# A change to a kernel

A Trainium2 kernel in raw Bass. Each change is traced through the code before it is run; then its result is given, and at the end why.

## The inputs

From the reference program:

~~~python
D_MODEL = 1024
BATCH = 1
SEQ = 512
DEPTH = 2
DEC_BATCH = 8
DEC_SEQ = 1
PAST_LEN = 256
PAGE_SIZE = 128
N_MIXERS = 2
N_HEADS = 16
HEAD_DIM = 64
N_KV = 4
GROUP = N_HEADS // N_KV
Q_DIM = N_HEADS * HEAD_DIM
KV_DIM = N_KV * HEAD_DIM
ROT_DIM = HEAD_DIM // 4
ROPE_THETA = 500000.0
D_FF = 2816
BLOCK = 64
N_SEL = 8
WINDOW = 512
CMP_HIDDEN = 128
FORCE = 1.0e4
N_IDX = 8
IDX_DIM = 64
DSA_TOPK = 256
Q_BLOCK = 128
NSA_COLS = Q_DIM + 6 * KV_DIM + 3 * N_HEADS
DSA_COLS = Q_DIM + 2 * KV_DIM + N_IDX * IDX_DIM + IDX_DIM + N_IDX
RMS_EPS = 1e-6
NEG = -1e30
kernel_name = 'nsa_dsa_macaron_hybrid_step'
_drawn_inputs = setup_inputs
def setup_inputs(seed: int = 0) -> dict:
    key = jax.random.key(seed)
    ks = jax.random.split(key, 20)
    n_a = len(range(0, DEPTH, N_MIXERS))
    n_b = len(range(1, DEPTH, N_MIXERS))
    n_pages = PAST_LEN // PAGE_SIZE
    n_used = DEC_BATCH * n_pages
    n_pool = n_used + n_used // 4
    win_buf = min(WINDOW, PAST_LEN)
    f32 = jnp.float32
    nrm = lambda k, shape, sc: jax.random.normal(k, shape, f32) * sc
    page_table = jax.random.permutation(ks[7], n_pool)[:n_used].reshape(DEC_BATCH, n_pages).astype(jnp.int32)
    return {
        'x_prompt': nrm(ks[0], (BATCH, SEQ, D_MODEL), 1.0),
        'x_sample': nrm(ks[1], (DEC_BATCH, DEC_SEQ, D_MODEL), 1.0),
        'cache_nsa_cmp': nrm(ks[2], (n_a, n_pool, PAGE_SIZE, 2, N_KV, HEAD_DIM), 1.0),
        'cache_nsa_slc': nrm(ks[3], (n_a, n_pool, PAGE_SIZE, 2, N_KV, HEAD_DIM), 1.0),
        'state_nsa_win': nrm(ks[4], (n_a, DEC_BATCH, win_buf, 2, N_KV, HEAD_DIM), 1.0),
        'cache_dsa_kv': nrm(ks[5], (n_b, n_pool, PAGE_SIZE, 2, N_KV, HEAD_DIM), 1.0),
        'cache_dsa_idx': nrm(ks[6], (n_b, n_pool, PAGE_SIZE, IDX_DIM), 1.0),
        'page_table': page_table,
        'norm_g': 1.0 + nrm(ks[8], (DEPTH, 3, D_MODEL), 0.01),
        'w_ffn_in': nrm(ks[9], (DEPTH, 2, D_MODEL, 2 * D_FF), D_MODEL ** -0.5),
        'w_ffn_out': nrm(ks[10], (DEPTH, 2, D_FF, D_MODEL), D_FF ** -0.5),
        'w_nsa_in': nrm(ks[11], (n_a, D_MODEL, NSA_COLS), D_MODEL ** -0.5),
        'w_nsa_out': nrm(ks[12], (n_a, Q_DIM, D_MODEL), Q_DIM ** -0.5),
        'nsa_cmp_pos': nrm(ks[13], (n_a, BLOCK, 2, HEAD_DIM), 0.1),
        'nsa_cmp_w1': nrm(ks[14], (n_a, 2, BLOCK, HEAD_DIM, CMP_HIDDEN), (BLOCK * HEAD_DIM) ** -0.5),
        'nsa_cmp_w2': nrm(ks[15], (n_a, 2, CMP_HIDDEN, HEAD_DIM), CMP_HIDDEN ** -0.5),
        'w_dsa_in': nrm(ks[16], (n_b, D_MODEL, DSA_COLS), D_MODEL ** -0.5),
        'w_dsa_out': nrm(ks[17], (n_b, Q_DIM, D_MODEL), Q_DIM ** -0.5),
        'final_norm_g': 1.0 + nrm(ks[18], (D_MODEL,), 0.01),
    }
def setup_inputs(seed=0):
    import zlib
    import numpy as np
    out = dict(_drawn_inputs(seed))
    spreads = {}
    factors = {}
    for name, (base, spread) in spreads.items():
        noise = np.random.default_rng([zlib.crc32(name.encode()), seed]).standard_normal(out[name].shape)
        drawn = base * np.exp(spread * noise) if base else spread * noise
        out[name] = jnp.asarray(drawn.astype(out[name].dtype))
    for name, factor in factors.items():
        out[name] = (out[name] * factor).astype(out[name].dtype)
    return out
~~~

## The kernel

This version passes the check below. Parts that the changes do not touch are left out, as marked.

~~~python
from contextlib import ExitStack
import concourse.bass as bass
from concourse import mybir
F32 = mybir.dt.float32
FR = mybir.dt.float32r
BF16 = mybir.dt.bfloat16
I32 = mybir.dt.int32
ACT = mybir.ActivationFunctionType
ALU = mybir.AluOpType
AX = mybir.AxisListType
ds = bass.ds
P = 128
D = 1024
KC = D // P
TP = 512
TS = 8
T = TP + TS
TH = T // 2
NT = 5
DFF = 2816
FH = DFF // P // 2
HEADS = 16
HD = 64
KV = 4
# ... lines 25 to 27 left out
NEG = -1e30
# ... lines 29 to 36 left out
    def add(self, name, count, src, cols, per=2):
        self.regions.append((name, self.total, count, src, cols, per))
        self.total += count
# ... lines 40 to 43 left out
        self.nc, self.sig, self.stream, self.const, self.c_const = nc, sig, Stream(), const, consts
# ... lines 45 to 56 left out
        self.ident, self.causal_f, self.ones, self.cos = views["ident"], views["causal_f"], views["ones"], views["cos"]
        self.sin, self.cadd, self.c01, self.hsel = views["sin"], views["cadd"], views["c01"], views["hsel"]
# ... lines 59 to 68 left out
        self.row_copied, self.y_done, self.stored = sem("row_copied"), sem("y_done"), sem("stored")
        self.start_squared, self.start_added = sem("start_squared"), sem("start_added")
        self.landed = [self.landed0, self.landed1]
# ... lines 72 to 117 left out
    for _ in range(count):
# ... lines 119 to 140 left out
    layer, which = n // 2, n % 2
    w_in = e.w_ffn_in[layer, which].rearrange("(k p) n -> p k n", p=P)
    w_out = e.w_ffn_out[layer, which].rearrange("(f p) n -> p f n", p=P)
    for half in range(2):
        def src_in(pair, side, at, half=half):
            return w_in[:, :, ds(at(pair * P + (side * DFF + half * FH * P)), P)]
        def src_out(pair, side, at, half=half):
# ... lines 148 to 157 left out
        def sb(name, shape, dt=F32):
            return ctx.enter_context(nc.sbuf_tensor(f"{name}_{n}", shape, dt))
# ... lines 160 to 353 left out
        self.sem, self.base = sem, 0
    def wait(self, eng, n):
        eng.wait_ge(self.sem, n + self.base)
class Chain:
    def __init__(self, eng, mark):
        self.eng, self.mark, self.n = eng, mark, 0
    def __call__(self, ins):
        ins.then_inc(self.mark.sem, 1)
        self.n += 1
        self.mark.wait(self.eng, self.n)
# ... lines 364 to 372 left out
def projection(e, name, norm, z, groups, cols):
# ... lines 374 to 377 left out
    with ExitStack() as ctx:
# ... lines 379 to 381 left out
        banks = [ctx.enter_context(nc.psum_tensor(f"{name}_z_ps{t}", [P, 512], F32)) for t in range(NT)]
# ... lines 383 to 385 left out
        z_ready, z_act, z_dve, pads = e.sig("z_ready", "z_read_act", "z_read_dve", "h_padded")
        packed, low_added = e.sig("h_packed", "z_low_added")
# ... lines 388 to 456 left out
        def out_of(g, t):
            rows = slice(0, TS if t == NT - 1 else P)
            if isinstance(g, int) and g < 2:
                return z[rows, t, g * 512:(g + 1) * 512].rearrange("p (g a d) -> p a g d", g=4, a=2)
            return z[rows, t, ds(g * 512, 512)]
# ... lines 462 to 465 left out
        def in_of(g, t, first=0):
            rows = slice(first, first + TS) if t == NT - 1 else slice(0, P)
            if isinstance(g, int) and g < 2:
                return banks[t][rows, :].rearrange("p (a g d) -> p a g d", g=4, a=2)
            return banks[t][rows, :]
        @block.scalar
        def _(act):
            def evacuate(g, t):
                if t == NT - 1:
                    act.wait_ge(e.unit_used, g * 4 + (u0 + 4))
                    if isinstance(g, int) and g == 0:
                        pads.wait(act, 2)
                    else:
                        low_added.wait(act, g)
                    act.activation(out_of(g, t), in_of(g, t), ACT.Copy, scale=e.rs_col[0:TS, t:t + 1])
                    act.activation(low_of(g), in_of(g, t, LOW - TP), ACT.Copy, scale=e.rs_col[0:TS, t:t + 1])\
                       .then_inc(z_act.sem, 1)
                    return
                z_ready.wait(act, g * 4 + (t + 1))
                act.activation(out_of(g, t), in_of(g, t), ACT.Copy, scale=e.rs_col[:, t:t + 1]).then_inc(z_act.sem, 1)
# ... lines 486 to 508 left out
        def _(dve):
            def evacuate(g, t):
                z_ready.wait(dve, g * 4 + (t + 1))
                dve.tensor_scalar(out_of(g, t), in_of(g, t), e.rs_col[:, t:t + 1], None, ALU.mult)\
                   .then_inc(z_dve.sem, 1)
# ... lines 514 to 554 left out
def split_hi4(e, act, base, g, side):
    slot = (base + side) % 2
    act.wait_ge(e.landed[slot], g * 32 + 16 * ((base + side) // 2 + 1))
    act.wait_ge(e.unit_used, g * 4 + (base + side - 1))
    act.activation(e.w_hi[slot][:, 0:1024], e.w_stage[slot][:, 0:1024], ACT.Copy).then_inc(e.hi_done, 1)
# ... lines 560 to 563 left out
                      e.w_hi[slot][:, 0:1024].bitcast(F32), ALU.subtract).then_inc(e.lo_done, 1)
# ... lines 565 to 573 stand in the diff
    chain(eng.tensor_tensor(v[:, :, :, 8:16], tc[:, :, :, 8:16], ts_[:, :, :, 0:8], ALU.add))
def turn_stage(e, name, z, jobs, q_parts, k_parts, stores):
# ... lines 576 to 578 left out
    with ExitStack() as ctx:
        t_c = [ctx.enter_context(nc.sbuf_tensor(f"{name}_rope{i}", [P, NT * 16 * n], F32))
               for i, n in enumerate((HEADS, HEADS, KV, KV))]
        ps = [ctx.enter_context(nc.psum_tensor(f"{name}_turn_ps{i}", [P, 512], F32)) for i in range(6)]
        q_rot, k_rot, turned, read_act, read_dve = e.sig("q_rotated", "k_rotated", "qk_turned", "turn_read_act",
# ... lines 584 to 586 left out
        def _(pe):
            for i, (src, _, _, need) in enumerate(jobs):
                if i >= 3:
                    (read_act if (i - 3) % 2 else read_dve).wait(pe, (i - 3) // 2 + 1)
                if need == "k":
                    k_rot.wait(pe, k_steps)
# ... lines 593 to 600 left out
        def copy_out(eng, i, copy, read):
            _, dst, scale, _ = jobs[i]
# ... lines 603 to 605 left out
            for at in range(0, P, n):
                copy(dst[at:at + n, 0:TP], ps[b][0:n, :], scale)
                ins = copy(dst[at:at + n, TP:T], ps[b + 1][0:n, 0:TS], scale)
# ... lines 609 to 628 left out
        def _(sp):
            k_rot.wait(sp, k_steps)
# ... lines 631 to 633 left out
    for s, n in ((q_rot, q_steps), (k_rot, k_steps), (turned, len(jobs)), (read_act, len(jobs) // 2),
                 (read_dve, (len(jobs) + 1) // 2)):
        s.base += n
# ... lines 637 to 643 stand in the diff
    M = 4 * S
    PT = 2560
    with ExitStack() as ctx:
        def sb(n, shape, dt=F32):
            return ctx.enter_context(nc.sbuf_tensor(f"{name}_{n}", shape, dt))
# ... lines 649 to 688 left out
        def _(pe):
            def scores(m):
                i, b, p = m % 4, m // 4 % nb, m // (4 * nb)
                width, bank = (i + 1) * P, s_ps[m % 2]
# ... lines 693 to 769 left out
        def _(act):
            def exp(m):
                i = m % 4
                for par in range(2):
# ... lines 774 to 776 left out
                    act.activation(probs[i][par][:, :], s_ps[m % 2][:, par, 0:(i + 1) * P], ACT.Exp,
                                   bias=neg_max[:, i, par:par + 1], accum_out=sums[:, i, par:par + 1]).then_inc(p_ready.sem, 1)
            def copy(s):
                t_ready.wait(act, 6 * s + 2)
                if s >= 2:
                    pv_done.wait(act, s - 1)
                for par in range(2):
                    ins = act.activation(pt_of(s, 1, par), t_ps[1][:, par * 256:(par + 1) * 256].rearrange("p (k n) -> p k n", n=P),
                                         ACT.Copy)
                ins.then_inc(act_copied.sem, 1)
# ... lines 787 to 804 left out
        def _(dve):
# ... lines 806 to 815 left out
            def copy(m):
                s, i = m // 4, m % 4
                if i == 0 and s >= 2:
                    pv_done.wait(dve, s - 1)
                for g, pars in groups_of(i):
                    t_ready.wait(dve, 6 * s + g + 1)
                    if i == 0:
                        dst = bass.AP(probs_t[s % 2], 0, [[PT, P], [2048, 2], [1, P]])
                    else:
                        dst = pt_of(s, i, pars[0])
                    k = len(pars) * (i + 1)
                    dve.tensor_copy(dst, t_ps[g % 2][:, 0:k * P].rearrange("p (k n) -> p k n", n=P)).then_inc(dve_copied.sem, 1)
# ... lines 828 to 834 left out
            for m in range(M + 1):
                s, i = m // 4, m % 4
                if m < M:
# ... lines 838 to 843 stand in the diff
                    output((s - 1) // nb - 1)
# ... lines 845 to 920 left out
def compress(e, z, kc_t, vc_prompt, vc_sample):
    nc = e.nc
    NB, PB = 41, 8
    PAIRS = 32
    LG, W1_SLOTS = 8, 4
    UNITS = 2 * PAIRS // LG
    with ExitStack() as ctx:
        def sb(n, shape, dt=F32):
            return ctx.enter_context(nc.sbuf_tensor(f"cmp_{n}", shape, dt))
        def psb(n, shape=(P, 512)):
            return ctx.enter_context(nc.psum_tensor(f"cmp_{n}", list(shape), F32))
        kt = sb("kt", [P, 2, KV, NB, PAIRS])
# ... lines 933 to 936 left out
        bias = sb("bias", [P, 2])
# ... lines 938 to 976 left out
        def spread(eng, n, copy):
            turned.wait(eng, n + 1)
            done, bank = (odd_done if n % 2 else even_done), t_ps[n % 4]
            for par in range(2):
                for a in range(2):
# ... lines 982 to 995 left out
                    ins = copy(dst, src)
# ... lines 997 to 1008 left out
        def _(pe):
            pos_in.wait(pe, 48)
            for n in range(TURNS):
# ... lines 1012 to 1021 left out
                else:
                    col = 1024 + (n - 18) * P
# ... lines 1024 to 1028 left out
            for u in range(UNITS):
                w1_in[u % W1_SLOTS].wait(pe, 16 * (u // W1_SLOTS + 1))
                c = u // (UNITS // 2)
                for l in range(LG):
                    pair = u % (UNITS // 2) * LG + l
# ... lines 1034 to 1063 left out
        def sb(n, shape, dt=F32):
            return ctx.enter_context(nc.sbuf_tensor(f"ca_{n}", shape, dt))
# ... lines 1066 to 1155 left out
def sample_loads(e, sp, rows, rows_of, landed, table=None):
# ... lines 1157 to 1164 left out
def sample_attention(e, name, sb_, rows, landed, kt_new, v_new, gate_w, first, bias=None, prefetch=None):
    nc = e.nc
    with ExitStack() as ctx:
        def sb(n, shape, dt=F32):
            return ctx.enter_context(nc.sbuf_tensor(f"{name}_{n}", shape, dt))
        def psb(n):
            return ctx.enter_context(nc.psum_tensor(f"{name}_{n}", [P, 512], F32))
        kt = sb("kt", [P, 2, 2, 257])
# ... lines 1173 to 1261 left out
def sample_compressed(e, sb_, kc_t, vc_sample, gate_w):
    nc = e.nc
    with ExitStack() as ctx:
# ... lines 1265 to 1267 left out
        s_ps, t_ps, o_ps = (ctx.enter_context(nc.psum_tensor(f"sc_{n}", [P, 512], F32)) for n in ("s_ps", "t_ps", "o_ps"))
# ... lines 1269 to 1325 left out
def nsa(e):
    nc = e.nc
    with ExitStack() as mix:
        def sb(n, shape, dt=F32, ctx=mix):
            return ctx.enter_context(nc.sbuf_tensor(f"nsa_{n}", shape, dt))
# ... lines 1331 to 1357 left out
        ot, att = sb("ot", [P, 8, T]), mix.enter_context(ExitStack())
# ... lines 1359 to 1361 left out
        qt, v_bd = sb("qt", [P, 8, T], ctx=att), sb("v_bd", [P, HEADS, HD], ctx=att)
# ... lines 1363 to 1385 left out
        rows = [z[:, i // 3, i % 3 * 512:(i % 3 + 1) * 512] for i in range(15)] + [last_rows]
        landed = [e.sig(*[f"sample_{n}_landed{i}" for i in range(4)]) for n in ("slc", "win")]
# ... lines 1388 to 1393 left out
        with ExitStack() as ctx:
            win = sb("win_rows", [P, 16, 512], ctx=ctx)
            win_rows = [win[:, i, :] for i in range(16)]
            sample_attention(e, "sslc", sb_, rows, landed[0], kn[0], z[0:TS, 4, 1792:2048], g_bh[:, 1:2], True,
                             prefetch=lambda sp: sample_loads(
# ... lines 1399 to 1405 left out
N_IDX = 8
TOPK = P
TOPK_S = 64
TAKEN = -3.0e38
# ... lines 1410 to 1426 stand in the diff
        def sb(n, shape, dt=F32):
            return ctx.enter_context(nc.sbuf_tensor(f"dsa_{n}", shape, dt))
        e.h_hi, e.h_lo = sb("h_hi", [P, KC, LOW + TS], FR), sb("h_lo", [P, KC, T], FR)
        z_low = sb("z_low", [TS, 512])
        qi_t, ki_t, wi = sb("qi_t", [P, 4, T]), sb("ki_t", [P, 1, T]), sb("wi", [P, NT, N_IDX])
        relu, score, top = [sb(f"relu{n}", [P, TP]) for n in range(4)], [None] + [sb(f"score{i}", [P, (i + 1) * P]) for i in range(1, 4)], sb("top", [P, 8])
        t_cos, t_sin = sb("rope_cos", [P, NT * 16 * 4]), sb("rope_sin", [P, NT * 16 * 4])
# ... lines 1434 to 1440 stand in the diff
        w_ps = pair_ps[0:64, 1, 0:8]
        pads, packed, rest_copied, z_ready, z_act, z_dve, low_added = e.sig(
            "h_padded", "h_packed", "df_rest_copied", "df_z_ready", "df_z_act", "df_z_dve", "df_low_added")
# ... lines 1444 to 1449 stand in the diff
            "df_pages_landed", "df_w_spread", "df_w_done", "df_qz_done", "df_sample_scores", "df_sample_relu", "df_k_turned")
# ... lines 1451 to 1459 stand in the diff
            for i in range(16):
                page = sp.value_load(e.table[0:1, i:i + 1], min_val=0, max_val=e.cache_dsa_idx.shape[1] - 1)
                sp.dma_start(pages[:, i, :], e.cache_dsa_idx[0, ds(page, 1)].rearrange("o p d -> (o p) d")).then_inc(pages_in.sem, 16)
            load_units(e, sp, first + 4, first + UNITS + 2)
# ... lines 1464 to 1470 stand in the diff
            sp.dma_start(e.dsa_kv_s[0].rearrange("b s c k d -> (b s) (c k d)"), z[0:TS, 4, 1024:1536]).then_inc(e.stored, 16)
            e.stores += 7
# ... lines 1473 to 1479 stand in the diff
                i, h = 1 + n // N_IDX, n % N_IDX
                weighed.wait(pool, n - N_IDX + 1)
                r = relu[n % 4][:, 0:(i + 1) * P]
                if h == 0:
                    pool.tensor_copy(score[i][:, :], r).then_inc(summed.sem, 1)
                else:
                    summed.wait(pool, n - N_IDX)
                    pool.tensor_tensor(score[i][:, :], r, score[i][:, :], ALU.add).then_inc(summed.sem, 1)
                if h == N_IDX - 1:
                    summed.wait(pool, n - N_IDX + 1)
                    pool.tensor_tensor(score[i][:, i * P:(i + 1) * P], score[i][:, i * P:(i + 1) * P], e.causal_f[:, :], ALU.add)\
                        .then_inc(score_done.sem, 1)
            def split(v):
                if v == FROM_POOL:
                    pool.wait_ge(e.lo_done, unit_of(v))
                split_lo(e, pool, unit_of(v), 0, 1024)
            pool.memset(e.h_hi[:, :, T:LOW].bitcast(F32), 0.0).then_inc(pads.sem, 1)
            pool.memset(z[:, NT - 1, :], 0.0).then_inc(pads.sem, 1)
# ... lines 1498 to 1529 stand in the diff
                pe.wait_ge(e.lo_done, u0 + 1)
                for k in range(KC):
                    pe.wait_ge(e.h_lo_done, KC * hn + k + 1)
                    w = slice(k * rest, (k + 1) * rest)
# ... lines 1534 to 1543 left out
            def tile(v, t):
                u, g, side = unit_of(v), v // 4, v % 4
                slot = u % 2
# ... lines 1547 to 1556 stand in the diff
                for kk in range(2):
                    k = 2 * side + kk
                    w = slice(kk * 512, (kk + 1) * 512)
# ... lines 1560 to 1566 left out
                if side == 3 and t < NT - 1:
                    m.then_inc(z_ready.sem, 1)
                if t == NT - 1:
                    m.then_inc(e.unit_used, 1)
            def x_free(job):
                (x_act if by_act(job - 1) else x_dve).wait(pe, jobs_of(by_act(job - 1), job - 1))
# ... lines 1573 to 1584 left out
            def turn_pages(n):
# ... lines 1586 to 1590 left out
                m.then_inc(x_turned.sem, 1)
            def turn_sample(job, col, count, keys=False):
# ... lines 1593 to 1597 left out
                m.then_inc(x_turned.sem, 1)
            def scores(p):
                i = 1 + p // 4
                if p == 0:
                    w_done.wait(pe, 1)
# ... lines 1603 to 1610 stand in the diff
                                  start=True, stop=True)
                m.then_inc(s_ready.sem, 1)
# ... lines 1613 to 1615 left out
                pe.matmul(w_ps, e.isel_t[0:TS, :], wi[0:TS, 4, :], start=True, stop=True).then_inc(w_ready.sem, 1)
# ... lines 1617 to 1623 stand in the diff
                    m = pe.matmul(pair_ps[0:64, 0, 256:257], qz[:, b * 64:(b + 1) * 64], ki_t[0:HD, 0, TP + b:TP + b + 1],
                                  start=b == 0, stop=b == TS - 1)
                m.then_inc(sample_ready.sem, 1)
            def sample_sum():
                x_free(SUM)
                sample_relu.wait(pe, 1)
                pe.matmul(x0[0:TS, 0:257], w_bd[:, :], relu_s[:, :], start=True, stop=True).then_inc(x_turned.sem, 1)
            def between(s):
                if s == 2:
                    turn_rest()
                elif s == 9:
                    ki_rot.wait(pe, 4)
                    turn(KEYS, 2048, HD)
                elif s == 10:
                    sample_weights()
# ... lines 1639 to 1665 stand in the diff
            for v in range(UNITS):
                for t in range(NT):
# ... lines 1668 to 1680 stand in the diff
                return z[rows, t, COLS[g]:COLS[g] + 512].rearrange("p (g a d) -> p a g d", g=4, a=2)
            return z[rows, t, COLS[g]:COLS[g] + 512]
        def in_of(g, t, rows):
            if g in (1, 2):
                return banks[t][rows, :].rearrange("p (a g d) -> p a g d", g=4, a=2)
            return banks[t][rows, :]
        @block.scalar
        def _(act):
            def evacuate(g, t):
                if t == NT - 1:
# ... lines 1691 to 1693 left out
                    else:
                        low_added.wait(act, g)
                    low = z_low[:, :].rearrange("p (g a d) -> p a g d", g=4, a=2) if g in (1, 2) else z_low[:, :]
                    act.activation(out_of(g, t, slice(0, TS)), in_of(g, t, slice(0, TS)), ACT.Copy, scale=e.rs_col[0:TS, t:t + 1])
                    act.activation(low, in_of(g, t, slice(LOW - TP, PACKED)), ACT.Copy, scale=e.rs_col[0:TS, t:t + 1])\
                       .then_inc(z_act.sem, 1)
                    return
# ... lines 1701 to 1706 stand in the diff
            def pair(p):
                i = 1 + p // 4
                s_ready.wait(act, p + 1)
                for n in (2 * p, 2 * p + 1):
                    if 4 <= n < N_IDX + 4:
                        first_summed.wait(act, n - 3)
                    elif n >= N_IDX + 4:
                        summed.wait(act, n - 3 - N_IDX)
                    act.activation(relu[n % 4][:, 0:(i + 1) * P], pair_ps[:, n % 2, 0:(i + 1) * P], ACT.Relu).then_inc(relu_done.sem, 1)
                if i >= 2:
                    for n in (2 * p, 2 * p + 1):
                        relu_done.wait(act, n + 1)
                        r = relu[n % 4][:, 0:(i + 1) * P]
                        act.activation(r, r, ACT.Copy, scale=wi[:, i, n % N_IDX:n % N_IDX + 1]).then_inc(weighed.sem, 1)
            def split(v):
                split_hi(e, act, unit_of(v), 0, 1024)
# ... lines 1723 to 1725 left out
            act.activation(e.rms_col[:, :], x0[:, 0:NT], ACT.Sqrt, bias=e.eps[:, :], scale=1.0 / D).then_inc(e.rms_done, 1)
# ... lines 1727 to 1730 left out
            x_turned.wait(act, KEYS + 1)
            act.activation(ki_t[0:HD, 0, 0:TP], x0[0:HD, :], ACT.Copy)
            act.activation(ki_t[HD:P, 0, 0:TP], x0[0:HD, :], ACT.Copy).then_inc(x_act.sem, 1)
# ... lines 1734 to 1736 left out
            evacuate(0, 0)
            evacuate(0, 2)
            split(5)
            evacuate(0, 4)
# ... lines 1741 to 1776 stand in the diff
            for j in range(4):
# ... lines 1778 to 1797 stand in the diff
                x_turned.wait(dve, job + 1)
                dve.tensor_scalar(dst, src, scale, None, ALU.mult).then_inc(x_dve.sem, 1)
            def weigh_first(h):
                relu_done.wait(dve, h + 1)
                s, r, w = score[1][:, :], relu[h % 4][:, 0:2 * P], wi[:, 1, h:h + 1]
                if h == 0:
                    dve.tensor_scalar(s, r, w, None, ALU.mult).then_inc(first_summed.sem, 1)
# ... lines 1805 to 1817 stand in the diff
            dve.wait_ge(e.h_lo_done, KC * hn + KC)
            dve.tensor_copy(e.h_hi[:, :, LOW:LOW + TS], e.h_lo[:, :, TP:T].bitcast(F32)).then_inc(packed.sem, 1)
            split(0)
            dve.wait_ge(e.rms_done, n_norm + 1)
            dve.reciprocal(e.rs_col[:, :], e.rms_col[:, :]).then_inc(e.rs_done, 1)
            chain(dve.tensor_copy(bias[:, 0, 0:P], e.causal_b[:, :]))
            dve.wait_ge(e.unit_used, u0 + 1)
            dve.tensor_copy(e.sq[0:rest, :].rearrange("p (a t) -> p a t", a=2), pair_ps[0:rest, :, 0:TH]).then_inc(rest_copied.sem, 1)
            split(1)
            dve.wait_ge(e.rs_done, n_norm + 1)
            x_turned.wait(dve, 1)
# ... lines 1829 to 1831 left out
            dve.tensor_scalar(z[0:TS, 4, 2048:DSA_COLS], x0[0:TS, 4 * rest:5 * rest], e.rs_col[0:TS, 4:5], None, ALU.mult)\
               .then_inc(x_dve.sem, 1)
            split(2)
            split(3)
            w_ready.wait(dve, 1)
            chain(dve.tensor_tensor(w_m[:, :], w_ps, e.imask[0:64, :], ALU.mult))
            chain(dve.tensor_reduce(w_col[:, :], w_m[:, :], AX.X, ALU.add))
# ... lines 1839 to 1853 stand in the diff
            qz_done.wait(dve, 1)
# ... lines 1855 to 1895 stand in the diff
    e.norm_n += 1
def dsa_regions(e):
    view = e.w_dsa_in[0].rearrange("(k p) n -> p k n", p=P)
    e.stream.add("dsa.rest", 1, lambda pair, side, at: view[:, :, 2048:DSA_COLS], KC * (DSA_COLS - 2048))
# ... lines 1900 to 1902 left out
def dsa(e):
    nc = e.nc
    with ExitStack() as mix:
        def sb(n, shape, dt=F32):
# ... lines 1907 to 1913 stand in the diff
        landed = e.sig(*[f"sample_slc_landed{i}" for i in range(4)])
        v_at = lambda kc, kv: z[:, kc, 1280 + kv * HD:1280 + (kv + 1) * HD]
# ... lines 1916 to 1922 stand in the diff
            def _(dve):
                dve.tensor_copy(kn[:, :, :], kt[:, :, TP:T])
        sample_setup(e, None, qt, sb_)
        sample_attention(e, "sdsa", sb_, rows, landed, kn, z[0:TS, 4, 1280:1536], None, True, bias=(e.esel_t[0:TS, :], bias_s))
        sample_finish(e, "dsa", sb_, ot[:, :, TP:T])
        out_projection(e, "dsa", ot, e.x_rows)
def start_stage(e, sum_squares):
    nc = e.nc
    with ExitStack() as ctx:
        rows = ctx.enter_context(nc.sbuf_tensor("x_rows", [P, NT, D], F32))
# ... lines 1933 to 1987 left out
def final_stage(e):
    nc = e.nc
    norm = 6
    with ExitStack() as ctx:
        y = ctx.enter_context(nc.sbuf_tensor("y", [P, KC, T], F32))
        rows = ctx.enter_context(nc.sbuf_tensor("y_rows", [P, NT, D], F32))
# ... lines 1994 to 2016 left out
        def _(act):
            act.wait_ge(e.stat_ready, n + 1)
            act.activation(e.rms[:, :].rearrange("p (a t) -> p a t", a=2), stat_ps[:, :, 0:TH], ACT.Sqrt,
                           bias=e.eps[:, :], scale=1.0 / D).then_inc(e.rms_done, 1)
# ... lines 2021 to 2047 left out
def constants():
# ... lines 2049 to 2056 left out
    def tiles(a):
# ... lines 2058 to 2066 left out
        "cos": tiles(np.cos(ang)), "sin": tiles(np.sin(ang)), "cadd": tiles(np.where(seen, 0, NEG)),
# ... lines 2068 to 2081 left out
def build(nc, ins, outs, plan=None):
    c_const = ins["c_const"]
    plan = plan or ["ffn0", "nsa", "ffn1", "ffn2", "dsa", "ffn3"]
    with ExitStack() as ctx:
        def sb(name, shape, dt=F32):
            return ctx.enter_context(nc.sbuf_tensor(name, shape, dt))
        signals = {}
        def sig(*names):
            for name in names:
                if name not in signals:
                    signals[name] = Signal(ctx.enter_context(nc.semaphore(name)))
            return [signals[name] for name in names]
# ... lines 2094 to 2111 left out
        e.table = sb("table", [1, 2 * TS], I32)
# ... lines 2113 to 2117 left out
        e.rms_col, e.rs_col = sb("rms_col", [P, NT]), sb("rs_col", [P, NT])
# ... lines 2119 to 2137 left out
    arrays, ins = {}, {}
# ... lines 2139 to 2142 left out
        ins[name] = nc.dram_tensor(name, a.shape, mybir.dt.from_np(a.dtype), kind="ExternalInput").ap()
# ... lines 2144 to 2147 left out
~~~

## The check

Each version is built for the chip and then run in the instruction-level simulator with its race detector on. The run must end, and the outputs must be finite and agree with the reference within bounds. A version can fail by a data race, a semaphore race, a deadlock, NaN or inf, wrong values, a read of memory that it has not written, or a refusal by the build. The simulator fills memory that was never written with NaN and refuses most reads of bytes that still belong to an earlier tile. The race detector takes semaphore waits and drains, with what follows from them, as order. Queue order serves between TensorE's matmuls and transposes, except in the row-tile case below; on another engine it does not order a compute instruction's write after an earlier compute instruction's read, whatever the distance. It also counts as data races, when nothing orders them, two engines on one PSUM bank and 32-partition quadrant, reads included; two matmuls from different row tiles of one tiling mode into one bank and quadrant; and two Pool instructions in which different Q7 cores both read or both write the same 16 partitions, the cores being counted from each operand's start partition. A wait on an engine's compute instruction covers its earlier compute instructions. Most reads of SBUF or PSUM bytes last written under another tensor's name are refused, padding included.

## Change 1, to the kernel above

~~~diff
--- before.py
+++ after.py
@@ -565,9 +565,10 @@
 def rope(chain, eng, x, heads, cos, sin, t_cos, t_sin):
     v = x.rearrange("p t (h d) -> p t h d", d=HD)
     both = v[:, :, :, 0:16]
-    shape = [P, NT, heads, 16]
+    rows, tiles = x.shape[0], x.shape[1]
+    shape = [rows, tiles, heads, 16]
     c4, s4 = (s.unsqueeze(2).to_broadcast(shape) for s in (cos, sin))
-    tc, ts_ = (s[:, 0:NT * heads * 16].rearrange("p (t h j) -> p t h j", t=NT, j=16) for s in (t_cos, t_sin))
+    tc, ts_ = (s[0:rows, 0:tiles * heads * 16].rearrange("p (t h j) -> p t h j", t=tiles, j=16) for s in (t_cos, t_sin))
     chain(eng.tensor_tensor(tc, both, c4, ALU.mult))
     chain(eng.tensor_tensor(ts_, both, s4, ALU.mult))
     chain(eng.tensor_tensor(v[:, :, :, 0:8], tc[:, :, :, 0:8], ts_[:, :, :, 8:16], ALU.subtract))
@@ -637,7 +638,7 @@
 class Branch:
     def __init__(self, kt, v_of, bias=None, gate=None):
         self.kt, self.v_of, self.bias, self.gate = kt, v_of, bias, gate
-def attention(e, name, qt, branches, compressed, ot, prefetch):
+def attention(e, name, qt, branches, compressed, ot, prefetch, aside=None):
     nc = e.nc
     nb = len(branches)
     S = 8 * nb
@@ -838,6 +839,8 @@
                     weigh(m)
                 if m + 2 < M:
                     maximum(m + 2)
+                if aside is not None:
+                    aside(dve, m)
                 if m >= 1 and i != 2:
                     copy(m - 1)
                 if i == 1 and s >= 2 and (s - 1) % nb == 0:
@@ -1410,17 +1413,17 @@
 IDX_SCALE = N_IDX ** -0.5
 def low_row_of(z, col):
     return z[0:TS, NT - 1, col:col + 512]
-def dsa_front(e, z, qt, kt, bias, bias_s):
+def dsa_front(e, z, qt, kt, bias, s_s):
     nc = e.nc
     u0, first = e.stream.start("dsa.rest"), e.stream.start("dsa.qi")
     rest = DSA_COLS - 2048
     n_norm, hn, sums = e.norm_n, e.h_n, e.sums
     COLS = (1536, 0, 512, 1024)
     GROUPS, UNITS = 4, 16
-    FROM_POOL = 9
+    FROM_POOL = 7
     PAGES, KEYS, QI, QI_SAMPLE, SUM, Q0, Q0_SAMPLE, Q1, Q1_SAMPLE = 2, 1, 6, 10, 11, 12, 16, 17, 21
     def by_act(job):
-        return job == KEYS or PAGES <= job < PAGES + 4 or (QI <= job < QI + 4 and (job - QI) % 2 == 0) or job >= Q0
+        return job == KEYS or PAGES <= job < PAGES + 4 or (QI <= job < QI + 4 and (job - QI) % 2 == 0) or job >= SUM
     def jobs_of(act, job):
         return sum(1 for k in range(job + 1) if by_act(k) == act)
     with ExitStack() as ctx:
@@ -1434,7 +1437,7 @@
         p_cos, p_sin = e.rms[:, 0:NT * 16 * 4], e.rs[:, 0:NT * 16 * 4]
         pages, kt_s = sb("is_rows", [P, 16, HD]), sb("is_kt", [HD, TS, 256])
         qz, w_m, w_col, w_bd = sb("is_qz", [HD, 8 * 72]), sb("is_w_m", [64, 8]), sb("is_w_col", [64, 1]), sb("is_w_bd", [64, TS])
-        relu_s, s_s, top_s = sb("is_relu", [64, 257]), sb("is_s", [TS, 257]), sb("is_top", [TS, 8])
+        relu_s = sb("is_relu", [64, 257])
         banks = [ctx.enter_context(nc.psum_tensor(f"dsa_z_ps{t}", [P, 512], F32)) for t in range(NT)]
         x0 = ctx.enter_context(nc.psum_tensor("dsa_x_ps", [P, 512], F32))
         pair_ps = ctx.enter_context(nc.psum_tensor("dsa_pair_ps", [P, 2, 512], F32))
@@ -1444,6 +1447,7 @@
         x_turned, x_act, x_dve, ki_rot, qi_rot, q0_rot, q1_rot, k_rot = e.sig(
             "df_turned", "df_turn_read_act", "df_turn_read_dve", "df_ki_rotated", "df_qi_rotated", "df_q0_rotated",
             "df_q1_rotated", "df_k_rotated")
+        qi_rot_dve, k_rot_dve = e.sig("df_qi_rotated_dve", "df_k_rotated_dve")
         wi_done, s_ready, relu_done, weighed, first_summed, summed, score_done, step = e.sig(
             "df_wi_done", "df_scores", "df_relu_done", "df_weighed", "df_first_summed", "df_summed", "df_score_done", "df_step")
         pages_in, w_ready, w_done, qz_done, sample_ready, sample_relu, k_turned = e.sig(
@@ -1451,9 +1455,12 @@
         block = ctx.enter_context(nc.Block())
         def unit_of(v):
             return first + v
-        def rope_heads(chain, eng, col, cos, sin):
-            for half in range(2):
-                rope(chain, eng, z[:, :, col + 256 * half:col + 256 * (half + 1)], 4, e.cos, e.sin, cos, sin)
+        def rope_prompt(chain, eng, col, heads, cos, sin):
+            rope(chain, eng, z[:, 0:4, col:col + heads * HD], heads, e.cos[:, 0:4, :], e.sin[:, 0:4, :], cos, sin)
+        def rope_sample(chain, eng, col, heads, cos, sin):
+            rope(chain, eng, z[0:TS, 4:5, col:col + heads * HD], heads, e.cos[0:TS, 4:5, :], e.sin[0:TS, 4:5, :], cos, sin)
+        def evacuated(t, g):
+            return t // 2 + 1 if g == 0 else 3 + 5 * (g - 1) + t + 1
         @block.sync
         def _(sp):
             load_units(e, sp, u0 + 2, first + 4)
@@ -1464,7 +1471,9 @@
             ki_rot.wait(sp, 4)
             sp.dma_start(e.dsa_idx_p[0, 0].rearrange("(t p) d -> p t d", p=P), z[:, 0:4, 2048:2112]).then_inc(e.stored, 16)
             sp.dma_start(e.dsa_idx_s[0].rearrange("b s d -> (b s) d"), z[0:TS, 4, 2048:2112]).then_inc(e.stored, 16)
-            k_rot.wait(sp, 4)
+            k_rot.wait(sp, 8)
+            k_rot_dve.wait(sp, 4)
+            z_act.wait(sp, evacuated(NT - 1, 3) + 4)
             kv = e.dsa_kv_p[0, 0].rearrange("(t p) c k d -> p t (c k d)", p=P)
             for t in range(4):
                 sp.dma_start(kv[:, t, :], z[:, t, 1024:1536]).then_inc(e.stored, 16)
@@ -1473,7 +1482,7 @@
         @block.gpsimd
         def _(pool):
             def low(g):
-                z_act.wait(pool, 3 * g + 3)
+                z_act.wait(pool, evacuated(NT - 1, g))
                 row = low_row_of(z, COLS[g])
                 pool.tensor_tensor(row, row, z_low[:, :], ALU.add).then_inc(low_added.sem, 1)
             def add(n):
@@ -1498,32 +1507,50 @@
             x_dve.wait(pool, 1)
             pool.tensor_scalar(wi[:, :, :], z[:, :, 2112:2120], IDX_SCALE, None, ALU.mult).then_inc(wi_done.sem, 1)
             rope(Chain(pool, ki_rot), pool, z[:, :, 2048:2112], 1, e.cos, e.sin, p_cos, p_sin)
+            z_act.wait(pool, 2)
+            z_dve.wait(pool, 2)
+            chain = Chain(pool, qi_rot)
+            rope_prompt(chain, pool, 1792, 4, p_cos, p_sin)
             low(0)
+            low_added.wait(pool, 1)
+            rope_sample(chain, pool, 1536, N_IDX, p_cos, p_sin)
+            split(7)
+            split(8)
+            for n in (8, 9, 10, 11, 12, 13):
+                add(n)
             split(9)
-            for n in (8, 9, 10, 11):
-                add(n)
+            add(14)
+            add(15)
             low(1)
             split(10)
-            for n in (12, 13, 14, 15):
-                add(n)
-            split(11)
             for n in (16, 17, 18, 19):
                 add(n)
-            split(12)
+            z_act.wait(pool, evacuated(3, 1))
+            low_added.wait(pool, 2)
+            chain = Chain(pool, q0_rot)
+            rope_prompt(chain, pool, 0, 4, p_cos, p_sin)
+            split(11)
+            rope_prompt(chain, pool, 256, 4, p_cos, p_sin)
+            rope_sample(chain, pool, 0, 8, p_cos, p_sin)
             for n in (20, 21, 22, 23):
                 add(n)
+            split(12)
             split(13)
             low(2)
-            z_dve.wait(pool, 6)
             low_added.wait(pool, 3)
-            rope_heads(Chain(pool, q1_rot), pool, 512, p_cos, p_sin)
+            chain = Chain(pool, q1_rot)
+            rope_prompt(chain, pool, 512, 4, p_cos, p_sin)
             split(14)
+            rope_prompt(chain, pool, 768, 4, p_cos, p_sin)
+            rope_sample(chain, pool, 512, 8, p_cos, p_sin)
             split(15)
             split_lo(e, pool, unit_of(16), 0, e.cols_of(unit_of(16)))
+            z_act.wait(pool, evacuated(3, 3))
+            chain = Chain(pool, k_rot)
+            rope_prompt(chain, pool, 1024, 2, p_cos, p_sin)
             low(3)
-            z_dve.wait(pool, 8)
             low_added.wait(pool, 4)
-            rope(Chain(pool, k_rot), pool, z[:, :, 1024:1280], KV, e.cos, e.sin, p_cos, p_sin)
+            rope_sample(chain, pool, 1024, KV, p_cos, p_sin)
         @block.tensor
         def _(pe):
             def rest_unit():
@@ -1547,10 +1574,10 @@
                 if t == 0:
                     pe.wait_ge(e.lo_done, u + 1)
                 if side == 0 and g >= 1:
-                    if t % 2 == 0:
-                        z_act.wait(pe, 3 * (g - 1) + t // 2 + 1)
+                    if g > 1 or t % 2 == 0:
+                        z_act.wait(pe, evacuated(t, g - 1))
                     else:
-                        z_dve.wait(pe, 2 * (g - 1) + t // 2 + 1)
+                        z_dve.wait(pe, t // 2 + 1)
                 if v == 0 and t == NT - 1:
                     pads.wait(pe, 1)
                     packed.wait(pe, 1)
@@ -1603,8 +1630,8 @@
                     x_act.wait(pe, jobs_of(True, KEYS))
                 else:
                     relu_done.wait(pe, 2 * p)
-                if p == 4:
-                    sample_relu.wait(pe, 1)
+                if p < 4:
+                    (x_act if p % 2 == 0 else x_dve).wait(pe, jobs_of(p % 2 == 0, QI + p))
                 for par in range(2):
                     rows, j = slice(par * HD, (par + 1) * HD), p % 4
                     m = pe.matmul(pair_ps[:, par, 0:(i + 1) * P], qi_t[rows, j, i * P:(i + 1) * P], ki_t[rows, 0, 0:(i + 1) * P],
@@ -1617,7 +1644,7 @@
             def sample_scores():
                 qz_done.wait(pe, 3)
                 x_act.wait(pe, jobs_of(True, PAGES + 3))
-                relu_done.wait(pe, 8)
+                relu_done.wait(pe, 24)
                 for b in range(TS):
                     pe.matmul(pair_ps[0:64, 0, 0:256], qz[:, b * 64:(b + 1) * 64], kt_s[:, b, :], start=b == 0, stop=b == TS - 1)
                 for b in range(TS):
@@ -1639,27 +1666,34 @@
                 elif 12 <= s < 16:
                     turn_pages(s - 12)
                 elif 20 <= s < 24:
-                    qi_rot.wait(pe, 4 if s < 22 else 8)
+                    (qi_rot_dve if s < 22 else qi_rot).wait(pe, 4)
                     turn(QI + s - 20, 1536 + (s - 20) * P, P)
-                elif s == 24:
+                    if s >= 22:
+                        scores(s - 22)
+                elif 24 <= s < 26:
+                    scores(s - 22)
+                elif s == 26:
+                    qi_rot.wait(pe, 8)
                     turn_sample(QI_SAMPLE, 1536, 4, True)
-                elif 25 <= s < 29:
-                    scores(s - 25)
-                elif s == 29:
+                elif 27 <= s < 34 and s % 2:
+                    scores(4 + (s - 27) // 2)
+                elif 37 <= s < 44 and s % 2:
+                    scores(8 + (s - 37) // 2)
+                elif s == 45:
                     sample_scores()
-                elif s == 31:
+                elif s == 47:
                     sample_sum()
-                elif 32 <= s < 48 and s % 2 == 0:
-                    scores(4 + (s - 32) // 2)
                 elif 48 <= s < 52:
                     q0_rot.wait(pe, 4 if s < 50 else 8)
                     turn(Q0 + s - 48, (s - 48) * P, P)
                 elif s == 52:
+                    q0_rot.wait(pe, 12)
                     turn_sample(Q0_SAMPLE, 0, 4)
                 elif 56 <= s < 60:
                     q1_rot.wait(pe, 4 if s < 58 else 8)
                     turn(Q1 + s - 56, 512 + (s - 56) * P, P)
                 elif s == 60:
+                    q1_rot.wait(pe, 12)
                     turn_sample(Q1_SAMPLE, 512, 4)
             rest_unit()
             statistics()
@@ -1668,13 +1702,16 @@
                     tile(v, t)
                     if t < NT - 1:
                         between(4 * v + t)
-            k_rot.wait(pe, 4)
+            x_act.wait(pe, jobs_of(True, Q1_SAMPLE))
+            sample_relu.wait(pe, 1)
             for c in range(2):
+                k_rot.wait(pe, 4) if c == 0 else k_rot_dve.wait(pe, 4)
                 for t in range(4):
-                    m = pe.transpose(banks[c][:, t * P:(t + 1) * P], z[:, t, 1024 + c * P:1024 + (c + 1) * P], e.ident[:, :])
+                    m = pe.transpose((x0[:, t * P:(t + 1) * P], pair_ps[:, 0, t * P:(t + 1) * P])[c], z[:, t, 1024 + c * P:1024 + (c + 1) * P], e.ident[:, :])
                 m.then_inc(k_turned.sem, 1)
+            k_rot.wait(pe, 8)
             for c in range(2):
-                m = pe.transpose(banks[2][:, c * TS:(c + 1) * TS], z[0:TS, NT - 1, 1024 + c * P:1024 + (c + 1) * P], e.ident[0:TS, 0:TS])
+                m = pe.transpose(pair_ps[:, 1, c * TS:(c + 1) * TS], z[0:TS, NT - 1, 1024 + c * P:1024 + (c + 1) * P], e.ident[0:TS, 0:TS])
             m.then_inc(k_turned.sem, 1)
         def out_of(g, t, rows):
             if g in (1, 2):
@@ -1701,6 +1738,11 @@
                 z_ready.wait(act, 4 * g + t + 1)
                 act.activation(out_of(g, t, slice(0, P)), in_of(g, t, slice(0, P)), ACT.Copy, scale=e.rs_col[:, t:t + 1])\
                    .then_inc(z_act.sem, 1)
+            def evacuate_keys(t):
+                z_ready.wait(act, 12 + t + 1)
+                act.activation(z[:, t, 1024:1280], banks[t][:, 0:256], ACT.Copy, scale=e.rs_col[:, t:t + 1]).then_inc(z_act.sem, 1)
+            def evacuate_values(t):
+                act.activation(z[:, t, 1280:1536], banks[t][:, 256:512], ACT.Copy, scale=e.rs_col[:, t:t + 1]).then_inc(z_act.sem, 1)
             def copy(job, dst, src, scale):
                 x_turned.wait(act, job + 1)
                 act.activation(dst, src, ACT.Copy, scale=scale).then_inc(x_act.sem, 1)
@@ -1741,36 +1783,37 @@
             split(6)
             copy(QI, qi_t[:, 0, 0:TP], x0[:, :], SCALE)
             copy(QI + 2, qi_t[:, 2, 0:TP], x0[:, :], SCALE)
-            split(7)
             wi_done.wait(act, 1)
             pair(0)
             pair(1)
+            split(7)
             pair(2)
+            pair(3)
+            pair(4)
             split(8)
-            pair(3)
+            pair(5)
+            pair(6)
+            for t in range(4):
+                evacuate(1, t)
+            split(9)
+            evacuate(1, 4)
+            pair(7)
+            split(10)
+            pair(8)
+            pair(9)
+            split(11)
+            pair(10)
+            pair(11)
+            split(12)
             sample_ready.wait(act, 1)
             act.activation(relu_s[:, :], pair_ps[0:64, 0, 0:257], ACT.Relu).then_inc(sample_relu.sem, 1)
-            evacuate(1, 0)
-            evacuate(1, 2)
-            split(9)
-            evacuate(1, 4)
-            pair(4)
-            pair(5)
-            split(10)
-            pair(6)
-            pair(7)
-            split(11)
-            pair(8)
-            pair(9)
-            split(12)
-            pair(10)
-            pair(11)
-            evacuate(2, 0)
-            evacuate(2, 2)
+            copy(SUM, s_s[:, :], x0[0:TS, 0:257], 1.0)
+            for t in range(4):
+                evacuate(2, t)
             split(13)
+            evacuate(2, 4)
             for j in range(4):
                 copy(Q0 + j, qt[:, j, 0:TP], x0[:, :], SCALE)
-            evacuate(2, 4)
             split(14)
             copy(Q0_SAMPLE, qt[:, 0:4, TP:T], x0[:, 0:4 * TS].rearrange("p (j b) -> p j b", b=TS), SCALE)
             split(15)
@@ -1778,20 +1821,22 @@
                 copy(Q1 + j, qt[:, 4 + j, 0:TP], x0[:, :], SCALE)
             split_hi(e, act, unit_of(16), 0, e.cols_of(unit_of(16)))
             copy(Q1_SAMPLE, qt[:, 4:8, TP:T], x0[:, 0:4 * TS].rearrange("p (j b) -> p j b", b=TS), SCALE)
-            for t in (0, 2, 4):
-                evacuate(3, t)
+            for t in range(4):
+                evacuate_keys(t)
+            evacuate(3, 4)
+            for t in (2, 0, 1, 3):
+                evacuate_values(t)
             k_turned.wait(act, 1)
-            act.activation(kt[:, 0, 0:TP], banks[0][:, :], ACT.Copy)
+            act.activation(kt[:, 0, 0:TP], x0[:, :], ACT.Copy)
             k_turned.wait(act, 3)
-            act.activation(kt[:, :, TP:T], banks[2][:, 0:2 * TS].rearrange("p (c b) -> p c b", b=TS), ACT.Copy)
+            act.activation(kt[:, :, TP:T], pair_ps[:, 1, 0:2 * TS].rearrange("p (c b) -> p c b", b=TS), ACT.Copy)
         @block.vector
         def _(dve):
             chain = Chain(dve, step)
-            def evacuate(g):
-                for t in (1, 3):
-                    z_ready.wait(dve, 4 * g + t + 1)
-                    dve.tensor_scalar(out_of(g, t, slice(0, P)), in_of(g, t, slice(0, P)), e.rs_col[:, t:t + 1], None, ALU.mult)\
-                       .then_inc(z_dve.sem, 1)
+            def evacuate(t):
+                z_ready.wait(dve, t + 1)
+                dve.tensor_scalar(out_of(0, t, slice(0, P)), in_of(0, t, slice(0, P)), e.rs_col[:, t:t + 1], None, ALU.mult)\
+                   .then_inc(z_dve.sem, 1)
             def split(v):
                 split_lo(e, dve, unit_of(v), 0, 1024)
             def copy(job, dst, src, scale):
@@ -1805,13 +1850,11 @@
                 else:
                     first_summed.wait(dve, h)
                     dve.scalar_tensor_tensor(s, r, w, s, ALU.mult, ALU.add).then_inc(first_summed.sem, 1)
-            def choose(i, rounds):
-                s = score[i][:, :]
-                for _ in range(rounds):
+            def choose(i):
+                s, width = score[i][:, :], (i + 1) * P
+                for _ in range(TOPK // 8):
                     chain(dve.max(top[:, :], s))
                     chain(dve.match_replace(s, top[:, :], s, TAKEN))
-            def chosen(i):
-                width = (i + 1) * P
                 chain(dve.tensor_scalar(bias[:, i, 0:width], score[i][:, :], TAKEN / 2, NEG, ALU.is_gt, ALU.mult))
                 chain(dve.tensor_tensor(bias[:, i, i * P:width], bias[:, i, i * P:width], e.causal_b[:, :], ALU.add))
             build_h_dve(e, dve, 4, hn)
@@ -1839,15 +1882,19 @@
             dve.tensor_scalar(w_bd[:, :], e.isel[0:64, :], w_col[:, :], None, ALU.mult).then_inc(w_done.sem, 1)
             split(4)
             dve.memset(qz[:, :], 0.0).then_inc(qz_done.sem, 1)
-            evacuate(0)
+            evacuate(1)
+            evacuate(3)
+            z_act.wait(dve, 2)
+            z_dve.wait(dve, 2)
+            rope_prompt(Chain(dve, qi_rot_dve), dve, 1536, 4, t_cos, t_sin)
             split(5)
-            z_act.wait(dve, 3)
-            low_added.wait(dve, 1)
-            z_dve.wait(dve, 2)
-            rope_heads(Chain(dve, qi_rot), dve, 1536, t_cos, t_sin)
-            split(6)
             copy(QI + 1, qi_t[:, 1, 0:TP], x0[:, :], SCALE)
             copy(QI + 3, qi_t[:, 3, 0:TP], x0[:, :], SCALE)
+            split(6)
+            for h in range(8):
+                weigh_first(h)
+            first_summed.wait(dve, 8)
+            chain(dve.tensor_tensor(score[1][:, P:2 * P], score[1][:, P:2 * P], e.causal_f[:, :], ALU.add))
             x_turned.wait(dve, QI_SAMPLE + 1)
             chain(dve.tensor_scalar(qi_t[:, :, TP:T], x0[:, 0:4 * TS].rearrange("p (j b) -> p j b", b=TS), SCALE, None, ALU.mult))
             dve.tensor_copy(ki_t[0:HD, 0, TP:T], x0[0:HD, 4 * TS:5 * TS]).then_inc(x_dve.sem, 1)
@@ -1855,41 +1902,15 @@
             for par in range(2):
                 dve.tensor_copy(qz[:, :].rearrange("p (b s) -> p b s", s=72)[:, :, par:8:2],
                                 qi_t[par * HD:(par + 1) * HD, :, TP:T].rearrange("p h b -> p b h")).then_inc(qz_done.sem, 1)
-            split(7)
-            for h in range(6):
-                weigh_first(h)
-            split(8)
-            for h in range(6, 8):
-                weigh_first(h)
-            first_summed.wait(dve, 8)
-            chain(dve.tensor_tensor(score[1][:, P:2 * P], score[1][:, P:2 * P], e.causal_f[:, :], ALU.add))
-            choose(1, 8)
-            evacuate(1)
-            choose(1, 8)
-            chosen(1)
-            z_act.wait(dve, 6)
-            low_added.wait(dve, 2)
-            z_dve.wait(dve, 4)
-            rope_heads(Chain(dve, q0_rot), dve, 0, t_cos, t_sin)
-            x_turned.wait(dve, SUM + 1)
-            dve.tensor_copy(s_s[:, :], x0[0:TS, 0:257]).then_inc(x_dve.sem, 1)
-            x_dve.wait(dve, jobs_of(False, SUM))
-            for _ in range(TOPK_S // 8):
-                chain(dve.max(top_s[:, :], s_s[:, :]))
-                chain(dve.match_replace(s_s[:, :], top_s[:, :], s_s[:, :], TAKEN))
-            chain(dve.tensor_scalar(bias_s[:, :], s_s[:, :], TAKEN / 2, NEG, ALU.is_gt, ALU.mult))
+            choose(1)
             score_done.wait(dve, 1)
-            choose(2, 10)
-            evacuate(2)
-            choose(2, 6)
-            chosen(2)
+            choose(2)
             score_done.wait(dve, 2)
-            choose(3, 14)
-            evacuate(3)
-            choose(3, 2)
-            chosen(3)
+            choose(3)
+            z_act.wait(dve, evacuated(3, 3))
+            rope_prompt(Chain(dve, k_rot_dve), dve, 1152, 2, t_cos, t_sin)
             k_turned.wait(dve, 2)
-            dve.tensor_copy(kt[:, 1, 0:TP], banks[1][:, :])
+            dve.tensor_copy(kt[:, 1, 0:TP], pair_ps[:, 0, :])
     pads.base += 2
     packed.base += 1
     e.h_n += 1
@@ -1907,7 +1928,22 @@
             return mix.enter_context(nc.sbuf_tensor(f"dsa_{n}", shape, dt))
         z, kn = sb("z", [P, NT, DSA_COLS]), sb("k_new", [P, 2, TS])
         bias_s, qt, kt, bias = sb("bias_s", [TS, 257]), sb("qt", [P, 8, T]), sb("kt", [P, 2, T]), sb("bias", [P, 4, TP], BF16)
-        dsa_front(e, z, qt, kt, bias, bias_s)
+        s_s, top_s = sb("is_s", [TS, 257]), sb("is_top", [TS, 8])
+        dsa_front(e, z, qt, kt, bias, s_s)
+        chosen, = e.sig("sample_chosen")
+        def choose_sample(dve, m):
+            k = m - 4
+            if k < 0 or k > TOPK_S // 4:
+                return
+            if k > 0:
+                chosen.wait(dve, k)
+            if k == TOPK_S // 4:
+                ins = dve.tensor_scalar(bias_s[:, :], s_s[:, :], TAKEN / 2, NEG, ALU.is_gt, ALU.mult)
+            elif k % 2 == 0:
+                ins = dve.max(top_s[:, :], s_s[:, :])
+            else:
+                ins = dve.match_replace(s_s[:, :], top_s[:, :], s_s[:, :], TAKEN)
+            ins.then_inc(chosen.sem, 1)
         ot, last_rows = sb("ot", [P, 8, T]), sb("last_rows", [P, 512])
         sb_ = SampleBuffers(sb("qbd", [P, 2304]), None, sb("o_rows", [P, 256]))
         rows = [z[:, i // 3, c:c + 512] for i in range(15) for c in ((0, 512, 1536)[i % 3],)] + [last_rows[:, :]]
@@ -1916,7 +1952,7 @@
         attention(e, "dsa_att", qt, [Branch(kt, v_at, bias)], None, ot,
                   lambda sp: sample_loads(
                       e, sp, rows, lambda i, page: e.cache_dsa_kv[0, ds(page, 1)].rearrange("o p c k d -> (o p) (c k d)"),
-                      landed, e.table))
+                      landed, e.table), choose_sample)
         with ExitStack() as ctx:
             block = ctx.enter_context(nc.Block())
             @block.vector
~~~

### Trace

1. The diff in order.
- `rope`: row and tile counts now come from `x`.
- `attention`: an `aside` hook on DVE.
- `dsa_front`: takes `s_s`; FROM_POOL 9→7; SUM moves to ACT.
- `s_s`, `top_s`: out of the inner context.
- New signals `qi_rot_dve`, `k_rot_dve`; helpers `rope_prompt`, `rope_sample`, `evacuated`.
- SP: new store waits.
- Pool: new order of ropes, splits, adds.
- PE: new bank waits, new `between` schedule, final transposes into `x0` and `pair_ps`.
- ACT: all prompt evacuations after group 0, keys and values apart.
- DVE: whole `choose`, half of the key rope.
- `dsa`: `choose_sample` during attention.

2. Shapes in `rope`. The prompt form with 4 heads uses 4*4*16 = 256 scratch columns of 320. The sample form with 8 heads uses 128 columns on 8 rows. `e.cos[:, 0:4, :]` broadcasts to [128,4,heads,16]. Full-tile callers get the old shape. Each rope has four chained increments, each followed by its wait, so Pool and DVE never reuse scratch unordered.

3. Do the `z_act` counts match? Group 0: t=0,2,4 give 1,2,3. Group 1: 4 to 8. Group 2: 9 to 13. Group 3: keys 14 to 17, `evacuate(3, 4)` 18, values 19 to 22. `evacuated(4,3)+4` = 22 and `evacuated(3,3)` = 17. `low(g)` waits 3, 8, 13, 18. PE in group 1 waits `z_act` t//2+1 for even t and `z_dve` 1, 2 for odd t, which DVE supplies. All agree.

4. Rope inputs. Pool 1792:2048 and DVE 1536:1792 both wait `z_act` 2 and `z_dve` 2, which is tiles 0..3. Sample ropes follow `low_added`. q0 waits 7, q1 follows `low(2)` with 13, keys wait 17. Pool takes 1024:1152 and DVE 1152:1280, so they are disjoint. `rope_sample` for keys follows `low(3)`. SP waits `k_rot` 8, `k_rot_dve` 4 and `z_act` 22, which covers everything it stores.

5. Rotation counts at PE. s=20,21 use the DVE half with 4; s=22,23 use Pool `qi_rot` 4; s=26 uses 8. q0 uses 4, 8, 12 and q1 likewise, each from 3 ropes. Each agrees.

6. `x0` jobs. DVE jobs are 0, 7, 9, 10; ACT has 1..6, 8 and 11..21. ACT copies in the order 6, 8, 11, 12.., and PE turns in job order. `x_free(SUM)` waits `x_dve` 4, given with the `ki_t` copy; job 12 waits the ACT count through 11, given by `copy(SUM,...)`.

7. Could the middle of the schedule deadlock? s=22: PE turns job 8 after DVE's job 7, then `scores(0)` waits ACT's job 6, which lies behind split(6); PE has passed v=4 by then. s=23: job 9, then `scores(1)` with `relu_done` 2 and `x_dve` 2. ACT does pair 0, pair 1, split(7); tile (5,4) follows s=23. s=24: v=6 needs DVE split(6), behind copy(QI+3), turned at s=23. s=25: `scores(3)` waits `relu_done` 6; pair(2) waits `first_summed` 1, 2 from DVE after split(6). It closes.

8. Next, s=27: `scores(4)` waits `relu_done` 8. Pool's split(7) and split(8) precede add(8); ACT gives split(8) before pair(5). pair(6) waits `summed` 1, 2 from add 8, 9. pair(7), n=14,15, waits 3, 4. Pool's split(9) sits after add(13), and ACT reaches its half after pair(6) and the group 1 evacuations of tiles 0 to 3. PE's tile(8,0) waits `z_act` 4, needing only scores(6) at s=31. No cycle.

9. Late middle: pair(8) waits 5, 6; pair(9) 7, 8 (add 14, 15, before Pool's split(10)); pair(10) 9, 10; pair(11) 11, 12 (add 18, 19, before the q0 rope). At s=43 `scores(11)` waits 22. At s=45 v=11 has split(11), and `sample_scores` waits 24, from pair(11). ACT's split(12) needs only v=10 used. The relu and sum at s=47 follow. Then evacuations 9..12, split(13) after v=11, `evacuate(2, 4)`, and Q0 copies. PE at s=49 waits the Q0 copy, which needs its own turn at s=48 and otherwise nothing later than v=11.

10. The end. v=14 needs split(14), placed between the q1 ropes; q1_rot 8 precedes Pool's split(15). ACT's split(15) follows Q0_SAMPLE at s=52. Keys are evacuated after Q1_SAMPLE at s=60. DVE's `choose` loops block only its key rope. This closes too.

11. `lo_done` changes owner at v=7. `if v == FROM_POOL: pool.wait_ge(e.lo_done, unit_of(v))` waits for all earlier units, and DVE splits stop at 6. Increments from the two engines stay ordered.

12. relu slots. n=8 overwrites slot 0 after `first_summed` 5, meaning h=4 read it; n=12 after `summed` 1, meaning add(8). `wi` reaches DVE through `relu_done`, whose ACT producer waited `wi_done`.

13. PSUM. `scores(p)` waits both halves relu'd. `sample_scores` waits 24. The removed `sample_relu` wait at p=4 is no longer needed, since sample work is after p=11. Final c=0 to `x0` follows Q1_SAMPLE's read; c=1 and the sample transposes go to pair banks 0 and 1 after `sample_relu` and 24. DVE reads bank 0 after 2 while PE writes bank 1; ACT reads that after 3. The Trainium skill (PSUM page) counts collisions per bank and quadrant, and these banks are distinct. Row-tile changes in those banks are separated by the semaphores.

14. `choose_sample`: nb=1, S=8, M=32, m=0..32. k=0..16 at m=4..20: eight max/replace pairs, then the threshold. Each k>0 waits `chosen` k, exactly the previous increments. The Trainium skill (VectorE page) warns that a same-engine read after write is unsafe without a semaphore; each step has it. `s_s` is written whole, [8,257], by ACT under the same tensor, one block earlier. `bias_s` is first read in the later sample block.

15. Space: `s_s` and `top_s` keep 1060 bytes alive through attention and sample attention. Attention's buffers are left out, so the total cannot be formed. Three semaphores are added, again with the total hidden.

16. Padding rows 8..127 of z tile 4 are not roped in 0:2048, but printed sample reads use `z[0:TS, ...]` there.

17. The forecast is a pass. The riskiest new access is ACT, Pool and DVE sharing z's key columns; `z_act.wait(dve, evacuated(3, 3))`, with the same wait on Pool, and disjoint columns close it. Residual risk lies in the hidden space total and hidden turn helpers.

Verdict before the run: it passes the check (chance of passing: 83 in 100).

### Result

The version passed the check. It also gave the right result on a Trainium2 chip.

## Why change 1 passed

A near version failed with a data race:

~~~text
RaceCondition: Single-core race (core 0)
READ(dsa_z) without proper synchronization with prior op WRITE(dsa_z) which is Activation instruction #758, but this READ is only synchronized with Activation instructions through #756. The current op is SDMA packets on HWDGE queue of SP (qSPDynamicHW) engines 0,1,2,3,4,5,6,7,8,9,10,11,12,13,14,15 (#320 on engine 0).
Prior Instruction I-12135 : ACT Activation out=[dt.float32@dsa_z_set+1280:[[10600, 128], [1, 256]]] in=[dt.float32@dsa_z_ps0_set+256:[[512, 128], [1, 256]], 0, dt.float32@rs_col_set:[[5, 128], [1, 1]], 0] func=ActivationFunctionType.Copy  update:S[df_z_act]++1
[cut]
~~~

From that version to this one:

~~~diff
--- before.py
+++ after.py
@@ -1474,5 +1474,5 @@
             k_rot.wait(sp, 8)
             k_rot_dve.wait(sp, 4)
-            z_act.wait(sp, 18)
+            z_act.wait(sp, evacuated(NT - 1, 3) + 4)
             kv = e.dsa_kv_p[0, 0].rearrange("(t p) c k d -> p t (c k d)", p=P)
             for t in range(4):
~~~

The easiest place to break was the key and value store. ACT now writes z columns 1024:1536 in two parts: keys raise `z_act` to 14..17, `evacuate(3, 4)` makes 18, and `evacuate_values` in the order 2, 0, 1, 3 makes 19..22. SP's `kv[:, t, :]` DMAs read both parts. `k_rot` and `k_rot_dve` prove the ropes of 1024:1280, and their own ACT waits reach no further than 18. `z_act.wait(sp, evacuated(NT - 1, 3) + 4)` waits for 22, which covers all four value writes.

The near version waited for 18. Its message shows the SP queue's read ordered with ACT only through #756, while #758 writes `dsa_z` at offset 1280 from `dsa_z_ps0`. That is the value copy of tile 0, the second after `evacuate(3, 4)`, hence 20. Likely the reader is the store of tile 0, since the message prints no operand for it.

The deciding rule comes from the code and the message: a wait on an engine's count covers only the instructions up to that count. The DMA page of the Trainium skill likewise leaves waiting to the issuing sequencer, so the DMA itself checks nothing later. The passing version was also right on a Trainium2 chip; the near version on a chip is not run.

The trace in hindsight. The forecast was right. Step 3 counted the value copies as 19 to 22, and step 4 matched SP's wait of 22 against every column stored, which is the place where the near version failed. Step 17 named the sharing of the key columns by ACT, Pool and DVE as the riskiest access; the near run points instead at SP's read of the value columns, which step 4 had already closed. Step 15 rested on left-out lines for the space and semaphore totals, and step 17 for the turn helpers; the pass settles that the build accepts both totals and that the helpers work with the new schedule.

To carry over. When one evacuation is split into parts so that a later stage can start early, recount the wait of every reader of the whole range, stores included: it must reach the last part, as waits on the early part's consumers do not cover it.
